# A change to a kernel

A Trainium2 kernel in raw Bass. Each change is traced through the code before it is run; then its result is given, and at the end why.

## The inputs

From the reference program:

~~~python
D_MODEL = 1024
BATCH = 1
SEQ = 1024
DEPTH = 1
DEC_BATCH = 1
DEC_SEQ = 64
PAST_LEN = 128
CHUNK = 64
SB_HEADS = 8
SB_HEAD_DIM = 128
SB_WIDTH = SB_HEADS * SB_HEAD_DIM
Q_BLOCK = 128
HG_HEADS = 8
HG_KEY_DIM = 128
HG_VAL_DIM = 128
HG_KEY_WIDTH = HG_HEADS * HG_KEY_DIM
HG_VAL_WIDTH = HG_HEADS * HG_VAL_DIM
HG_BLOCK = CHUNK // 4
LB_FLOOR = 1e-30
N_EXPERTS = 64
TOP_K = 8
N_GROUPS = 8
TOPK_GROUPS = 4
D_EXPERT = 256
D_SHARED = 256
ROUTE_SCALE = 2.5
EXPERT_BLOCK = 128
NEG_BIG = -1e9
ALPHA = (2 * DEPTH) ** 0.25
BETA = (8 * DEPTH) ** -0.25
LN_EPS = 1e-5
RMS_EPS = 1e-6
IN_SPLITS = (SB_WIDTH, SB_WIDTH, SB_WIDTH, HG_KEY_WIDTH, HG_KEY_WIDTH, HG_VAL_WIDTH, HG_VAL_WIDTH, D_MODEL, D_MODEL)
IN_WIDTH = sum(IN_SPLITS)
kernel_name = "stickbreak_hgrn2_moe_deepnorm_stream"
F32 = jnp.float32
_drawn_inputs = setup_inputs
def setup_inputs(seed: int = 0) -> dict:
    key = jax.random.key(seed)
    ks = jax.random.split(key, 24)
    def nrm(k, shape, scale):
        return jax.random.normal(k, shape, F32) * scale
    col_scale = jnp.asarray(np.concatenate(
        [np.full((s,), BETA if i in (2, 5) else 1.0, np.float32) for i, s in enumerate(IN_SPLITS)]))
    return {
        "x_prompt": nrm(ks[0], (BATCH, SEQ, D_MODEL), 1.0),
        "x_sample": nrm(ks[1], (DEC_BATCH, DEC_SEQ, D_MODEL), 1.0),
        "cache_sb_k": nrm(ks[2], (DEPTH, DEC_BATCH, PAST_LEN, SB_HEADS, SB_HEAD_DIM), 1.0),
        "cache_sb_v": nrm(ks[3], (DEPTH, DEC_BATCH, PAST_LEN, SB_HEADS, SB_HEAD_DIM), BETA),
        "state_hgrn": nrm(ks[4], (DEPTH, DEC_BATCH, HG_HEADS, HG_KEY_DIM, HG_VAL_DIM), 0.5),
        "ln_in_g": 1.0 + nrm(ks[5], (D_MODEL,), 0.02),
        "ln_in_b": nrm(ks[6], (D_MODEL,), 0.02),
        "w_in": nrm(ks[7], (DEPTH, D_MODEL, IN_WIDTH), D_MODEL ** -0.5) * col_scale,
        "w_out": nrm(ks[8], (DEPTH, SB_WIDTH, D_MODEL), SB_WIDTH ** -0.5 * BETA),
        "hg_norm": 1.0 + nrm(ks[9], (DEPTH, HG_VAL_DIM), 0.02),
        "hg_lb_logits": nrm(ks[10], (DEPTH, HG_KEY_WIDTH), 0.1),
        "ln1_g": 1.0 + nrm(ks[11], (DEPTH, D_MODEL), 0.02),
        "ln1_b": nrm(ks[12], (DEPTH, D_MODEL), 0.02),
        "w_router": nrm(ks[13], (DEPTH, D_MODEL, N_EXPERTS), D_MODEL ** -0.5),
        "router_bias": nrm(ks[14], (DEPTH, N_EXPERTS), 0.01),
        "w_exp_gate": nrm(ks[15], (DEPTH, N_EXPERTS, D_MODEL, D_EXPERT), D_MODEL ** -0.5),
        "w_exp_up": nrm(ks[16], (DEPTH, N_EXPERTS, D_MODEL, D_EXPERT), D_MODEL ** -0.5),
        "w_exp_down": nrm(ks[17], (DEPTH, N_EXPERTS, D_EXPERT, D_MODEL), D_EXPERT ** -0.5 * BETA),
        "w_sh_gate": nrm(ks[18], (DEPTH, D_MODEL, D_SHARED), D_MODEL ** -0.5),
        "w_sh_up": nrm(ks[19], (DEPTH, D_MODEL, D_SHARED), D_MODEL ** -0.5),
        "w_sh_down": nrm(ks[20], (DEPTH, D_SHARED, D_MODEL), D_SHARED ** -0.5 * BETA),
        "ln2_g": 1.0 + nrm(ks[21], (DEPTH, D_MODEL), 0.02),
        "ln2_b": nrm(ks[22], (DEPTH, D_MODEL), 0.02),
    }
def setup_inputs(seed=0):
    import zlib
    import numpy as np
    out = dict(_drawn_inputs(seed))
    spreads = {}
    factors = {'cache_sb_k': 3.578, 'state_hgrn': 8.0, 'hg_norm': 3.02, 'ln2_g': 2.749, 'ln2_b': 2.828}
    for name, (base, spread) in spreads.items():
        noise = np.random.default_rng([zlib.crc32(name.encode()), seed]).standard_normal(out[name].shape)
        drawn = base * np.exp(spread * noise) if base else spread * noise
        out[name] = __import__('jax').numpy.asarray(drawn.astype(out[name].dtype))
    for name, factor in factors.items():
        out[name] = (out[name] * factor).astype(out[name].dtype)
    return out
~~~

## The kernel

This version passes the check below. Parts that the changes do not touch are left out, as marked.

~~~python
from contextlib import ExitStack
import concourse.bass as bass
import numpy as np
from concourse import mybir
F32 = mybir.dt.float32
I32 = mybir.dt.int32
U32 = mybir.dt.uint32
F32R = mybir.dt.float32r
ACT = mybir.ActivationFunctionType
ALU = mybir.AluOpType
AX = mybir.AxisListType
P = 128
D = 1024
KT = D // P
# ... lines 15 to 17 left out
HEADS = 8
# ... lines 19 to 26 left out
SCALE = P ** -0.5
# ... lines 28 to 74 left out
def split_high(act, hi, x):
    return act.activation(hi, x, ACT.Copy)
# ... lines 77 to 91 left out
def build(nc, a, o):
    ctx = ExitStack()
    with ctx:
        def sb(name, shape, dt=F32):
            return ctx.enter_context(nc.sbuf_tensor(name, shape, dt))
# ... lines 97 to 105 left out
        before = sb("before", [P, P])
# ... lines 107 to 117 left out
        with ExitStack() as mix_ctx:
            def msb(name, shape, dt=F32):
                return mix_ctx.enter_context(nc.sbuf_tensor(name, shape, dt))
            xT = [msb(name, [P, KT, T], F32R) for name in ("xTh", "xTl")]
            woh, wol = (x[:, :, 0:D] for x in xT)
            with ExitStack() as c2:
# ... lines 124 to 127 left out
                small = c2.enter_context(nc.sbuf_tensor("small", [P, 2], F32))
# ... lines 129 to 139 left out
def constants(nc, ident, ones, before):
    with Phase(nc, "set_up") as (block, (set_up,)):
        @block.gpsimd
        def _(pool):
# ... lines 144 to 147 left out
            pool.affine_select(out=before[:, :], in_=before[:, :], compare_op=ALU.is_ge, fill=0.0, base=-1,
                               pattern=[[1, P]], channel_multiplier=-1).then_inc(set_up, 1)
            pool.affine_select(out=ident[:, :], in_=ident[:, :], compare_op=ALU.not_equal, fill=1.0, base=0,
                               pattern=[[-1, P]], channel_multiplier=1).then_inc(set_up, 1)
            pool.wait_ge(set_up, 5)
class Weights:
    def __init__(self, nc, name):
        self.nc, self.name = nc, name
    def __enter__(self):
        self.stack = ExitStack()
        self.raw = self.stack.enter_context(self.nc.sbuf_tensor(self.name + "_raw", [P, 2, KT, P], F32))
        self.high, self.low = (self.stack.enter_context(self.nc.sbuf_tensor(self.name + n, [P, 2, KT, P], F32R))
# ... lines 160 to 177 left out
class MixerSteps:
    def __init__(self):
        self.list, self.groups, self.last, self.at = [], [], [], {}
# ... lines 181 to 183 left out
        for h in range(HEADS):
            f, i, r = (self.three(x, h) for x in ("hf", "hi", "I"))
            n = self.three("N", h - 1) if h else [None] * 3
# ... lines 187 to 202 left out
        self.tail = self.add(self.three("N", HEADS - 1))
        self.count, done = [], [0, 0]
        for n, (kind, _, _) in enumerate(self.list):
            e = 0 if kind == "N" else n % 2
            done[e] += 1
            self.count.append((e, done[e]))
# ... lines 209 to 212 left out
    def add(self, entries):
        lo = len(self.list)
        for kind, h, i in entries:
            if kind in COLUMNS and i == 0:
                self.groups.append((kind, h))
                self.last.append(None)
            if kind in COLUMNS:
                self.last[self.groups.index((kind, h))] = len(self.list) + 1
            self.at[kind, h, i] = len(self.list)
            self.list.append((kind, h, i))
        return lo, len(self.list)
    def wait_evacuated(self, eng, sems, kind, h, n=3):
        need = {}
        for i in range(n):
            e, c = self.count[self.at[kind, h, i]]
# ... lines 228 to 230 left out
def mixer(nc, a, o, xn_d, st, xT, woh, wol, ps, ident, ones, before, trir, cap, masks, lbc, small, mT_d):
    S = MixerSteps()
    UN = attention_units()
    NU = len(UN)
    LEAD = 3
    NG = len(S.groups)
    base = 4
    Z, C, PB, OH, KE, SU = (0, 1), 2, (0, 1), 2, 3, 4
    XD = np.cumsum([0] + DIFFS).tolist()
    XE = np.cumsum([0] + EXPS).tolist()
    diag = [n for n, u in enumerate(UN) if u[5]]
    with ExitStack() as c:
        def sb(name, shape, dt=F32):
            return c.enter_context(nc.sbuf_tensor(name, shape, dt))
        w = c.enter_context(Weights(nc, "w_mix"))
        qT, kT, rT, bT, kh, tmp, lsa, hg, gh, gs, oT, osbT = (
            sb(n + "_m", [P, T]) for n in "qT kT rT bT kh tmp lsa hg gh gs oT osbT".split())
        hq = sb("hq_m", [P, 2, T])
        rs = hg
        vrow, krow, vi = (sb(n + "_m", [P, NT, P]) for n in "vrow krow vi".split())
        st_ = sb("states_m", [P, 4, P])
        aT, ke = sb("aT_m", [P, 2, P]), sb("ke_m", [P, 2, P])
        ckr, ckT, cv = (sb(n + "_m", [P, P]) for n in "ckr ckT cv".split())
        eb = sb("eb_m", [P, NT])
        with ExitStack() as attention_only:
            z, l = (attention_only.enter_context(nc.sbuf_tensor(n + "_m", [P, b, 512], F32)) for n, b in (("z", 5), ("l", 3)))
            sph, spl = (attention_only.enter_context(nc.sbuf_tensor(n + "_m", [P, 3, 512], F32R)) for n in ("sph", "spl"))
        with ExitStack() as entry_only:
            xr = entry_only.enter_context(nc.sbuf_tensor("xr_m", [P, 4, D], F32))
            g_in, b_in = (entry_only.enter_context(nc.sbuf_tensor(n + "_m", [P, D], F32)) for n in ("g_in", "b_in"))
            tri = entry_only.enter_context(nc.sbuf_tensor("tri", [P, 2, P], F32))
        x, pm = sb("x_m", [P, 2, NL + 1, 256]), sb("pm_m", [P, 2, NL + 1, P])
        qe = sb("qe_m", [P, T])
        epsc, hn = small[:, 0:1], small[:, 1:2]
        with Phase(nc, "arrived0 arrived1 rounded split mm_done act_read dve_read hn_in ck_in cv_in s_in v_out k_out s_out m_out "
                       "z_done abs_done e_done l_done z_copied sp_raw sp_done hi_done lo_done c_done arg_raw arg_done w_done o_done "
                       "osb_copied pa pd diff_done exp_done eb_done qe_exp qe_done x_done p_done masked a_done ke_done ke_copied "
                       "y_done oT_copied su_done s_done sg_done silu_done g_done squares root_ready u_raw merged wo_in wo_high wo_low last_s par_in xr0 xr1 xr2 xr3 var_ready rstd_ready entry_s shift_ready normed scaled xn_ready turned x_high x_low xs0 xs1 xs2 xs3 "
                       "memo built lb_in lb_act lb_dve") as (block, (
                arrived0, arrived1, rounded, split, mm_done, act_read, dve_read, hn_in, ck_in, cv_in, s_in, v_out, k_out, s_out, m_out,
                z_done, abs_done, e_done, l_done, z_copied, sp_raw, sp_done, hi_done, lo_done, c_done, arg_raw, arg_done, w_done, o_done,
                osb_copied, pa, pd, diff_done, exp_done, eb_done, qe_exp, qe_done, x_done, p_done, masked, a_done, ke_done, ke_copied,
                y_done, oT_copied, su_done, s_done, sg_done, silu_done, g_done, squares, root_ready, u_raw, merged, wo_in, wo_high, wo_low, last_s,
                par_in, xr0, xr1, xr2, xr3, var_ready, rstd_ready, entry_s, shift_ready, normed, scaled, xn_ready, turned, x_high, x_low,
                xs0, xs1, xs2, xs3, memo, built, lb_in, lb_act, lb_dve)):
            read = (act_read, dve_read)
            arrived = (arrived0, arrived1)
            x_in, x_out = (xr0, xr1, xr2, xr3), (xs0, xs1, xs2, xs3)
            CONSTANTS = 3 + 3 * NL + 2
            def turned_tile(part, t, b):
                m = rows(t)
                return (part[:, 4 * b:4 * b + 4, t * P:t * P + m],
                        ps[:, 2 * (t % 2) + b, :].rearrange("p (k n) -> p k n", k=4)[:, :, 0:m])
            PA, PD = 7, 5 + NT
            staged = [w.raw[:, 0, :, :].rearrange("p k n -> p (k n)"), w.raw[:, 1, :, :].rearrange("p k n -> p (k n)"),
                      qT[:, 0:D], kT[:, 0:D], rT[:, 0:D], hq[:, HEADS % 2, 0:D],
                      vrow[:, 0:KT, :].rearrange("p t c -> p (t c)"), krow[:, 0:KT, :].rearrange("p t c -> p (t c)")]
            projected = S.last[-1]
            EARLY = 4
            def destination(kind, h, i):
                if kind in ("V", "I", "K"):
                    rowbuf = {"V": vrow, "I": vi, "K": krow}[kind]
                    return rowbuf[:DEC, NT - 1, :] if i == 2 else rowbuf[:, 4 * i:4 * i + 4, :]
                if kind == "X":
                    return ckT[:, :]
                c0, cw = CHUNKS[i]
                if kind == "hq":
                    return hq[:, h % 2, c0:c0 + cw]
                return {"q": qT, "k": kT, "v": rT, "hf": bT, "hi": rT, "hg": hg, "gh": gh, "gs": gs, "N": rs}[kind][:, c0:c0 + cw]
            def source(n):
                kind, h, i = S.list[n]
                bank = 5 + n % 3
                if kind in ("V", "I", "K"):
                    return ps[:DEC, bank, 0:P] if i == 2 else ps[:, bank, :].rearrange("p (t c) -> p t c", t=4)
                if kind == "X":
                    return ps[:, bank, 0:P]
                return ps[:, bank, 0:CHUNKS[i][1]]
            def room_for(eng, kind, h, seen):
                if (kind, h) in seen or h == 0:
                    return
                seen.add((kind, h))
                if kind == "V":
                    eng.wait_ge(v_out, 32 * h)
                if kind == "K":
                    eng.wait_ge(k_out, 32 * h)
                if kind in ("hg", "gh"):
                    eng.wait_ge(merged, h)
                if kind == "gs":
                    eng.wait_ge(m_out, 16 * h)
            @block.sync
            def _(sp):
                def load(g):
# ... lines 323 to 326 left out
                    sp.dma_start(w.raw[:, g % 2, :, :], a["w_in"][0].rearrange("(k p) n -> p k n", p=P)[:, :, c0:c0 + P]) \
                        .then_inc(arrived[g % 2], 16)
# ... lines 329 to 340 left out
                def cache_keys_in(h):
                    if h:
                        sp.wait_ge(mm_done, S.at["X", h - 1, 0] + 1)
                    sp.dma_start(ckr[:, :], a["cache_sb_k"][0, 0, :, h, :]).then_inc(ck_in, 16)
                def cache_values_in(h):
                    if h:
                        sp.wait_ge(o_done, NU * h)
                    sp.dma_start(cv[:, :], a["cache_sb_v"][0, 0, :, h, :]).then_inc(cv_in, 16)
                def merged_out(h):
                    sp.wait_ge(merged, h + 1 if h < HEADS - 1 else HEADS - 1 + len(CHUNKS))
                    sp.dma_start(mT_d[:, h, :], gs[:, :]).then_inc(m_out, 16)
# ... lines 352 to 354 left out
                        sp.wait_ge(x_out[t % 4], 16 * (t // 4))
                        sp.wait_ge(turned, t - 3)
                    src = a["x_prompt"][0, t * P:t * P + m, :] if t < NT - 1 else a["x_sample"][0, :, :]
                    sp.dma_start(xr[:m, t % 4, :], src).then_inc(x_in[t % 4], 16)
                def x_store(t):
                    m = rows(t)
                    sp.wait_ge(xn_ready, t + 1)
                    sp.dma_start(xn_d[t * P:t * P + m, :], xr[:m, t % 4, :]).then_inc(x_out[t % 4], 16)
                x_load(0)
                x_load(1)
                sp.dma_start(g_in[:, :], a["ln_in_g"].partition_broadcast(P)).then_inc(par_in, 16)
                sp.dma_start(b_in[:, :], a["ln_in_b"].partition_broadcast(P)).then_inc(par_in, 16)
                x_load(2)
                load(0)
                x_load(3)
                load(1)
                with nc.allow_non_contiguous_dma(reason="a few numbers, once"):
                    sp.dma_start(hn, a["hg_norm"].rearrange("a c -> c a")).then_inc(hn_in, 16)
                    sp.dma_start(lbc[:, 0, :], a["hg_lb_logits"].rearrange("a (h c) -> c (a h)", c=P)).then_inc(lb_in, 16)
                cache_keys_in(0)
                cache_values_in(0)
                state_in(0)
                for t in range(NT):
                    x_store(t)
                    if t + 4 < NT:
                        x_load(t + 4)
                for g in range(2, NG):
                    load(g)
                    h, i = (g - base) // 9, (g - base) % 9
                    if g >= base and i == 3:
                        S.wait_evacuated(sp, read, "V", h)
                        rows_out(vrow, o[3], o[6], h, v_out)
                        S.wait_evacuated(sp, read, "K", h)
                        rows_out(krow, o[2], o[5], h, k_out)
                        if h:
                            states_out(h - 1)
# ... lines 391 to 401 stand in the diff
                sp.wait_ge(y_done, NT * (HEADS - 1))
                sp.wait_ge(v_out, 32 * HEADS)
                sp.wait_ge(k_out, 32 * HEADS)
                for k in range(HEADS):
                    sp.dma_start(staged[k], a["w_out"][0, k * P:(k + 1) * P, :]).then_inc(wo_in, 16)
                states_out(HEADS - 1)
                merged_out(HEADS - 1)
                sp.wait_ge(v_out, 32 * HEADS)
                sp.wait_ge(k_out, 32 * HEADS)
                sp.wait_ge(s_out, 32 * HEADS)
                sp.wait_ge(m_out, 16 * HEADS)
            @block.tensor
            def _(pe):
                def fill(span):
                    for n in range(*span):
                        kind, h, i = S.list[n]
                        if n >= 3:
                            e, cnt = S.count[n - 3]
                            pe.wait_ge(read[e], cnt)
                        bank = 5 + n % 3
                        if kind in COLUMNS:
                            g = S.groups.index((kind, h))
                            if i == 0:
                                pe.wait_ge(split, g + 1)
                            c0, cw = CHUNKS[i]
                            if n < S.pre[0] + 6:
                                pe.wait_ge(x_low, 2 * -(-(c0 + cw) // P))
                            for k in range(KT):
                                mm = split_product(pe, ps[:, bank, 0:cw], w.high[:, g % 2, k, :], w.low[:, g % 2, k, :],
                                                   xT[0][:, k, c0:c0 + cw], xT[1][:, k, c0:c0 + cw], k == 0, k == KT - 1)
                        elif kind == "N":
                            if i == 0 or h == HEADS - 1:
                                pe.wait_ge(squares, h + 1 + (i if h == HEADS - 1 else 0))
                            c0, cw = CHUNKS[i]
                            mm = pe.matmul(ps[:, bank, 0:cw], ones[:, :], rs[:, c0:c0 + cw], start=True, stop=True)
# ... lines 437 to 446 left out
                        mm.then_inc(mm_done, 1)
                def attention(h):
                    u0 = NU * h
                    def scores(n):
                        bank, j, qa, wd, c0, dg, first, last = UN[n]
# ... lines 452 to 468 left out
                    def sums(n):
# ... lines 470 to 472 left out
                        if n == 0 and h == 0:
                            pe.wait_ge(built, CONSTANTS)
# ... lines 475 to 554 left out
                            else:
                                pe.wait_ge(s_done, j)
                            mm = pe.matmul(ps[:, OH, off:off + m], st_[:, 2 if cn == NT - 1 else cn % 2, :], qe[:, c0:c0 + m],
                                           start=False, stop=True)
                        mm.then_inc(y_done, 1)
                        pe.wait_ge(ke_copied, j + 1)
                        if j:
                            pe.wait_ge(s_done, j)
                        pe.matmul(ps[:, SU, 0:P], ke[:m, j % 2, :], vi[:m, cn, :], start=True, stop=True).then_inc(su_done, 1)
                    fill(S.hgrn[h][0])
                    products(0)
                    for cn in range(NT):
                        if cn + 1 < NT:
                            products(cn + 1)
                        fill(S.hgrn[h][cn + 1])
                        outputs(cn)
                def turn(t):
                    m = rows(t)
                    pe.wait_ge(xn_ready, t + 1)
                    if t >= 2:
                        pe.wait_ge(x_low, 2 * (t - 1))
                    for k in range(KT):
                        mm = pe.transpose(ps[:, 2 * (t % 2) + k // 4, (k % 4) * P:(k % 4) * P + m], xr[:m, t % 4, k * P:(k + 1) * P],
                                          ident[:m, :m])
                    mm.then_inc(turned, 1)
                for t in range(NT):
                    turn(t)
                    if t in (3, 4, 6, 7):
                        n = (3, 4, 6, 7).index(t)
                        fill((n, n + 1))
                fill((4, S.pre[1]))
                for h in range(HEADS):
                    attention(h)
                    hgrn(h)
                fill(S.tail)
# ... lines 590 to 611 stand in the diff
                    act.wait_ge(oT_copied, 3 * (h + 1))
                    act.wait_ge(g_done, 2 * (h + 1))
                    act.activation(rs[:, :], oT[:, :], ACT.Square).then_inc(squares, 1)
                def roots(h):
                    S.wait_evacuated(act, read, "N", h)
                    act.activation(rs[:, :], rs[:, :], ACT.Exp, scale=-0.5).then_inc(root_ready, 1)
                def attention(h):
                    u0 = NU * h
                    def shape(n):
                        j, wd = UN[n][1], UN[n][3]
                        return (P if j < 0 else rows(j)), wd, (u0 + n) % 3
                    def front(n):
                        kr, wd, s = shape(n)
                        lt = l[:kr, s, 0:wd]
                        u = u0 + n
                        act.wait_ge(z_copied, u + 1)
                        if u >= 3:
                            act.wait_ge(lo_done, u - 2)
                        act.activation(lt, z[:kr, u % 5, 0:wd], ACT.Abs).then_inc(abs_done, 1)
                        act.wait_ge(abs_done, u + 1)
                        act.activation(lt, lt, ACT.Exp, scale=-1.0).then_inc(e_done, 1)
                        act.wait_ge(e_done, u + 1)
                        act.activation(lt, lt, ACT.Ln, bias=1.0).then_inc(l_done, 1)
                    def back(n):
                        kr, wd, s = shape(n)
                        u = u0 + n
                        act.wait_ge(arg_done, u + 1)
                        act.activation(z[:kr, u % 5, 0:wd], z[:kr, u % 5, 0:wd], ACT.Exp).then_inc(w_done, 1)
                    def turn(n, *args, **kw):
                        act.activation(*args, **kw).then_inc(pa, 1)
                        act.wait_ge(pa, PA * h + n)
                    for n in range(LEAD):
                        front(n)
                    for n in range(NU + 1):
                        if n + LEAD < NU:
# ... lines 647 to 652 left out
                        if n == 2:
# ... lines 654 to 657 left out
                            turn(2, tmp[:, :], tmp[:, :], ACT.Exp, scale=-1.0)
                            turn(3, tmp[:, :], tmp[:, :], ACT.Ln, bias=1.0)
                        if n == 5:
                            act.wait_ge(pd, PD * h + 1)
                            if h == 0:
                                act.wait_ge(lb_dve, 9)
                            turn(4, tmp[:, :], bT[:, :], ACT.Abs, bias=lbc[:, 2, h:h + 1])
                            turn(5, tmp[:, :], tmp[:, :], ACT.Exp, scale=-1.0)
                            turn(6, tmp[:, :], tmp[:, :], ACT.Ln, bias=1.0)
                        if n == 6 and h:
                            roots(h - 1)
                        if n == 8:
                            act.wait_ge(pd, PD * h + 3)
                            turn(7, kh[:, :], kh[:, :], ACT.Exp, bias=lbc[:, 3, h:h + 1])
                def hgrn(h):
# ... lines 673 to 683 left out
                    def keys_out(cn):
# ... lines 685 to 688 left out
                        act.activation(ke[:m, j % 2, :], ps[:m, KE, 0:P], ACT.Copy).then_inc(ke_copied, 1)
# ... lines 690 to 699 left out
                    for cn in range(NT):
# ... lines 701 to 715 left out
                        if cn in (3, 7, 8):
                            b, width = cn // 4 * 512 if cn < 8 else SEQ, DEC if cn == 8 else 512
                            act.wait_ge(y_done, NT * h + cn + 1)
                            act.activation(oT[:, b:b + width], ps[:, OH, 0:width], ACT.Copy).then_inc(oT_copied, 1)
                def high(t):
                    act.wait_ge(turned, t + 1)
                    for b in range(2):
                        split_high(act, *turned_tile(xT[0], t, b)).then_inc(x_high, 1)
                for t in range(NT):
# ... lines 725 to 728 left out
                    if t >= 2:
                        high(t - 2)
                    act.wait_ge(shift_ready, t + 1)
                    act.activation(xr[:m, t % 4, :], xr[:m, t % 4, :], ACT.Identity, scale=stt[:, 16:17], bias=stt[:, 17:18]).then_inc(normed, 1)
                    if t in (7, 8):
                        evacuate(t - 7, t - 6)
                high(NT - 2)
                high(NT - 1)
                log_set()
                act.wait_ge(lb_dve, 1)
                act.activation(lbc[:, 2, :], lbc[:, 1, :], ACT.Exp).then_inc(lb_act, 1)
                evacuate(2, 6)
                act.wait_ge(lb_dve, 5)
                act.activation(lbc[:, 2, :], lbc[:, 0, :], ACT.Ln, scale=2.0 ** LN_SHIFT).then_inc(lb_act, 1)
                act.wait_ge(lb_dve, 6)
                act.activation(lbc[:, 3, :], lbc[:, 1, :], ACT.Ln).then_inc(lb_act, 1)
# ... lines 745 to 755 left out
                for i, (c0, cw) in enumerate(CHUNKS):
                    evacuate(S.tail[0] + i, S.tail[0] + i + 1)
                    act.wait_ge(act_read, S.count[S.tail[0] + i][1])
                    act.activation(rs[:, c0:c0 + cw], rs[:, c0:c0 + cw], ACT.Exp, scale=-0.5).then_inc(root_ready, 1)
                act.wait_ge(wo_in, 16 * HEADS)
                act.wait_ge(mm_done, projected)
                for k in range(EARLY, HEADS):
                    act.wait_ge(wo_high, k)
                    split_high(act, woh[:, k, :], staged[k]).then_inc(wo_high, 1)
            @block.vector
            def _(dve):
                seen = set()
                def evacuate(lo, hi):
                    for n in range(lo, hi):
                        kind, h, i = S.list[n]
                        if S.count[n][0] != 1:
                            continue
                        dve.wait_ge(mm_done, n + 1)
                        room_for(dve, kind, h, seen)
                        if kind == "q":
                            dve.tensor_scalar(destination(kind, h, i), source(n), SCALE, None, ALU.mult).then_inc(dve_read, 1)
                        else:
                            dve.tensor_copy(destination(kind, h, i), source(n)).then_inc(dve_read, 1)
# ... lines 779 to 967 left out
                def scale(t):
# ... lines 969 to 985 left out
                dve.memset(tri[:, :, :], 1.0).then_inc(memo, 1)
                dve.memset(masks[:, :, :], 1.0).then_inc(memo, 1)
                dve.memset(small[:, 0:1], RMS_EPS).then_inc(memo, 1)
                for t in range(NT):
# ... lines 990 to 992 left out
                    scale(t)
# ... lines 994 to 997 left out
                gain(NT - 1)
                low(NT - 2)
                low(NT - 1)
                lb = Chain(dve, lb_dve)
                dve.wait_ge(lb_in, 16)
                lg = lbc[:, 0, :]
                lb(dve.tensor_tensor(lbc[:, 1, :], lg, lg, ALU.subtract))
                evacuate(2, 6)
                dve.wait_ge(lb_act, 1)
                lb(dve.reciprocal(lbc[:, 0, :], lbc[:, 2, :]))
                lb(dve.tensor_tensor(lbc[:, 0, :], lbc[:, 0, :], lbc[:, 2, :], ALU.mult))
                lb(dve.tensor_tensor(lbc[:, 0, :], lbc[:, 0, :], lbc[:, 0, :], ALU.subtract))
                lb(dve.tensor_scalar(lbc[:, 0, :], lbc[:, 0, :], LB_FLOOR, None, ALU.max))
                lb(dve.tensor_scalar(lbc[:, 1, :], lbc[:, 0, :], -1.0, 1.0, ALU.mult, ALU.add))
                dve.wait_ge(lb_act, 2)
                lb(dve.tensor_scalar(lbc[:, 0, :], lbc[:, 2, :], -LN_SHIFT * LN2, None, ALU.add))
                dve.wait_ge(lb_act, 3)
                lb(dve.tensor_scalar(lbc[:, 2, :], lbc[:, 0, :], -1.0, None, ALU.mult))
                dve.wait_ge(built, CONSTANTS)
                lb(dve.tensor_scalar(cap[:, :], before[:, :], 1e30, -1e30, ALU.mult, ALU.add))
                evacuate(6, S.pre[1])
                silu_queries(0)
                for h in range(HEADS):
                    attention(h)
                    hgrn(h)
                last_merge()
                for k in range(EARLY, HEADS):
                    dve.wait_ge(wo_high, k + 1)
                    split_low(dve, wol[:, k, :], staged[k], woh[:, k, :]).then_inc(wo_low, 1)
            @block.gpsimd
            def _(pool):
                g = 0
                def split_due(done):
                    nonlocal g
                    while g < NG and (g < 2 or S.last[g - 2] <= done):
# ... lines 1033 to 1039 stand in the diff
                def merge(h, i):
                    if i == 0:
                        pool.wait_ge(oT_copied, 3 * (h + 1))
                        pool.wait_ge(g_done, 2 * (h + 1))
                        if h == 0:
                            pool.wait_ge(hn_in, 16)
                        pool.tensor_scalar(gh[:, :], gh[:, :], hn, None, ALU.mult).then_inc(u_raw, 1)
                        pool.wait_ge(u_raw, 3 * h + 1)
                        pool.tensor_tensor(gh[:, :], gh[:, :], oT[:, :], ALU.mult).then_inc(u_raw, 1)
                    if i == 1:
                        pool.wait_ge(root_ready, h + 1)
                        pool.wait_ge(u_raw, 3 * h + 2)
                        pool.tensor_tensor(gh[:, :], gh[:, :], rs[:, :], ALU.mult).then_inc(u_raw, 1)
                    if i == 2:
                        pool.wait_ge(u_raw, 3 * h + 3)
                        pool.tensor_tensor(gs[:, :], gs[:, :], gh[:, :], ALU.add).then_inc(merged, 1)
                def attention(h):
                    u0 = NU * h
                    for n in range(NU):
                        split_due(S.attn[h][max(n - LEAD + 1, 0)][0])
                        j, wd = UN[n][1], UN[n][3]
                        kr = P if j < 0 else rows(j)
                        u = u0 + n
                        s = u % 3
                        pool.wait_ge(sp_done, u + 1)
                        if u >= 3:
                            pool.wait_ge(c_done, u - 1)
                        high, low = sph[:kr, s, 0:wd], spl[:kr, s, 0:wd]
                        pool.tensor_copy(high, l[:kr, s, 0:wd]).then_inc(hi_done, 1)
                        pool.wait_ge(hi_done, u + 1)
                        split_low(pool, low, l[:kr, s, 0:wd], high).then_inc(lo_done, 1)
                        if h and n in (3, 10, 11):
                            merge(h - 1, (3, 10, 11).index(n))
                def hgrn(h):
                    def times(p):
                        c0, cw = PARTS[p]
# ... lines 1076 to 1094 left out
                    for cn in range(NT):
# ... lines 1096 to 1098 left out
                        if cn == 6 and h == HEADS - 1:
                            pool.wait_ge(wo_in, 16 * HEADS)
                            pool.wait_ge(mm_done, projected)
# ... lines 1102 to 1120 left out
                def keep(ap, at, pattern, cm):
                    nonlocal n
                    pool.affine_select(out=ap, in_=ap, compare_op=ALU.is_ge, fill=0.0, base=at, pattern=pattern,
                                       channel_multiplier=cm).then_inc(built, 1)
                    n += 1
                    pool.wait_ge(built, n)
# ... lines 1127 to 1132 left out
                pool.wait_ge(memo, 3)
                keep(tri[:, 0, :], 0, [[-1, P]], 1)
                keep(tri[:, 1, :], -1, [[1, P]], -1)
                pool.tensor_copy(trir[:, :, :], tri[:, :, :]).then_inc(built, 1)
# ... lines 1137 to 1151 left out
def bridge(nc, a, ps, ident, ones, before, st, woh, wol, mT_d, xn_d, h2_d, ys_d, tok_d, plan_d, gates_d, only_d, dest_d, picks_d,
           pairs_d, step_d, limit_d, place, order):
    FILL = SLOTS // P
    with ExitStack() as c:
        def sb(name, shape, dt=F32):
            return c.enter_context(nc.sbuf_tensor(name, shape, dt))
# ... lines 1158 to 1192 left out
        with Phase(nc, "r_in par_in m_in0 m_in1 x_in0 x_in1 m_high m_low mm_done sum_done dve_s var_ready root_ready scaled y_ready "
                       "stored0 stored1 t_done h_copied r_done s_done chosen_done routed pos_done slot_read dest_done sent filled "
                       "w_in g_done u_done sl_done h_done d_done y_left y_right yo0 yo1 pooled cleared spare_out cnt_done ranked ordered planned kept") as (
                block, (r_in, par_in, m_in0, m_in1, x_in0, x_in1, m_high, m_low, mm_done, sum_done, dve_s, var_ready, root_ready,
# ... lines 1197 to 1202 left out
            @block.sync
# ... lines 1204 to 1255 left out
            @block.tensor
            def _(pe):
                def project(t, b):
# ... lines 1259 to 1266 left out
                    mm.then_inc(mm_done, 1)
# ... lines 1268 to 1305 left out
                def gate_up(n):
# ... lines 1307 to 1317 left out
                    for wt, bank, done in ((wg, G, g_done), (wu, U, u_done)):
# ... lines 1319 to 1323 left out
                        mm.then_inc(done, 1)
# ... lines 1325 to 1370 left out
            @block.vector
            def _(dve):
                ch = Chain(dve, dve_s)
                def sums(t):
# ... lines 1375 to 1377 left out
                    for b in range(2):
                        half = y[:m, t % 2, cols(b)]
                        dve.wait_ge(mm_done, 2 * t + b + 1)
# ... lines 1381 to 1386 left out
                def scale(t):
# ... lines 1388 to 1512 left out
                for t in range(NT):
                    sums(t)
                    scale(t)
# ... lines 1516 to 1536 left out
            @block.scalar
            def _(act):
                def evacuate(t):
                    m = rows(t)
                    act.wait_ge(t_done, t + 1)
                    for b in range(2):
                        act.activation(xT[:, 4 * b:4 * b + 4, t * P:t * P + m],
                                       ps[:, TB + b, :].rearrange("p (k n) -> p k n", k=4)[:, :, 0:m], ACT.Copy).then_inc(h_copied, 1)
# ... lines 1545 to 1561 left out
                def rows_out(t):
# ... lines 1563 to 1568 left out
                    act.activation(ys[:m, t % 2, cols(0)], ps[:m, G, :], ACT.Copy).then_inc(y_left, 1)
                    act.wait_ge(d_done, 2 * t + 2)
                    act.activation(ys[:m, t % 2, cols(1)], ps[:m, U, :], ACT.Copy).then_inc(y_right, 1)
                def high(t):
                    m = rows(t)
                    act.wait_ge(m_in[t % 2], 16 * (t // 2 + 1))
                    if t >= 2:
                        act.wait_ge(mm_done, 2 * (t - 1))
                    split_high(act, mh[:, t % 2, :, 0:m], mT[:, t % 2, :, 0:m]).then_inc(m_high, 1)
# ... lines 1578 to 1582 left out
                high(0)
                high(1)
                for t in range(NT):
                    if t >= 1 and t + 1 < NT:
                        high(t + 1)
# ... lines 1588 to 1616 left out
            @block.gpsimd
            def _(pool):
# ... lines 1619 to 1638 left out
                pool.iota(tokens[:, :], pattern=[[P, NT]], base=0, channel_multiplier=1).then_inc(pooled, 1)
                pool.iota(numi[:, :], pattern=[[1, NE]], base=0, channel_multiplier=0).then_inc(pooled, 1)
                pool.iota(rowi[:, :], pattern=[[0, 1]], base=0, channel_multiplier=1).then_inc(pooled, 1)
# ... lines 1642 to 1647 left out
                pool.affine_select(out=earlier[:, :, :], in_=earlier[:, :, :], compare_op=ALU.is_ge, fill=0.0, base=-1,
# ... lines 1649 to 1659 left out
def experts(nc, a, ps, ident, tok_d, h2_d, ys_d, place, order, bufs):
# ... lines 1661 to 1668 left out
    with ExitStack() as c:
        def sb(name, shape, dt=F32):
            return c.enter_context(nc.sbuf_tensor(name, shape, dt))
# ... lines 1672 to 1684 left out
        with Phase(nc, "cleared gu_part gu_sum g_in0 g_in1 u_in0 u_in1 d_in0 d_in1 idx_ready x_in0 x_in1 t_done x_high x_low gh gl uh ul dh dl "
                       "g_done u_done s_done h_s h_high h_done d_done y_ready back_ready w_ready st0 st1 tb_in numbered tb_f tbT_done tab_s sp_s") as (block, (
# ... lines 1687 to 1690 left out
            high, low = (gh, uh, dh), (gl, ul, dl)
            GATE, UP, DOWN = range(3)
            def source(n, e):
                return a[n][0, bass.ds(e, 1), :, :].rearrange("o (k p) n -> p (o k) n", p=P)
            def high_part(act, which, e):
                arrived, raw, hi = ((g_in, wg, wgh), (u_in, wu, wuh), (d_in, wd, wdh))[which]
                act.wait_ge(arrived[e % 2], 16 * (e // 2 + 1))
                if e:
                    act.wait_ge(*((d_done, 2 * upto[e]) if which == DOWN else ((g_done, u_done)[which], e)))
                split_high(act, hi[:, :, :], raw[:, e % 2, :, :]).then_inc(high[which], 1)
            def low_part(dve, which, e):
                raw, hi, lo = ((wg, wgh, wgl), (wu, wuh, wul), (wd, wdh, wdl))[which]
                dve.wait_ge(high[which], e + 1)
                split_low(dve, lo[:, :, :], raw[:, e % 2, :, :], hi[:, :, :]).then_inc(low[which], 1)
# ... lines 1705 to 1713 left out
            @block.sync
            def _(sp):
                names = ("w_exp_gate", "w_exp_up", "w_exp_down")
                expert = {e: e for e in range(STATIC)}
                def load(which, e):
                    arrived, raw = ((g_in, wg), (u_in, wu), (d_in, wd))[which]
                    if e not in expert:
                        expert[e] = sp.value_load(order[0:1, e:e + 1], min_val=0, max_val=NE - 1)
                    sp.dma_start(raw[:, e % 2, :, :], source(names[which], expert[e])).then_inc(arrived[e % 2], 16)
# ... lines 1723 to 1735 left out
            @block.gpsimd
            def _(pool):
                pool.iota(rowi[:, :], pattern=[[0, 1]], base=0, channel_multiplier=1).then_inc(numbered, 1)
# ... lines 1739 to 1776 left out
            @block.tensor
            def _(pe):
# ... lines 1779 to 1789 left out
                def gate_up(e):
                    cap = PLACE_CAP[e]
                    pe.wait_ge(x_low, upto[e + 1])
                    for which, wh, wl, bank, done in ((GATE, wgh, wgl, GB, g_done), (UP, wuh, wul, UB, u_done)):
# ... lines 1794 to 1805 left out
                        mm.then_inc(done, 1)
# ... lines 1807 to 1837 left out
            @block.scalar
            def _(act):
                def x_high_part(e):
                    act.wait_ge(t_done, e + 1)
                    for hi, _, src in transposed(e):
                        split_high(act, hi, src).then_inc(x_high, 1)
                def copy_rows(e):
                    b = e % 2
                    act.activation(wcol[:, b, :], tabw[:, e:e + 1, :].rearrange("p a j -> p (a j)"), ACT.Copy).then_inc(w_ready, 1)
                    act.wait_ge(w_ready, e + 1)
                    for n in range(2 * tiles[e]):
# ... lines 1849 to 1853 left out
                        act.activation(yo[:m, b, j, q * 512:(q + 1) * 512], ps[:m, DB[n], :], ACT.Copy,
                                       scale=wcol[:m, b, j:j + 1]).then_inc(y_ready, 1)
# ... lines 1856 to 1876 left out
            @block.vector
# ... lines 1878 to 1933 left out
def late_slots(nc, tok_d, dest_d, picks_d, pairs_d, step_d, limit_d):
    with ExitStack() as c:
        def sb(name, shape, dt=F32):
            return c.enter_context(nc.sbuf_tensor(name, shape, dt))
# ... lines 1938 to 1941 left out
        pf, df, before = (sb(n, [P, NT * TOPK]) for n in ("lpf", "ldf", "lbefore"))
        hot, prod = sb("lhot", [P, TOPK, NE]), sb("lprod", [P, TOPK, NE])
        with Phase(nc, "lin numbered ldve placed lout", ("lout",)) as (block, (lin, numbered, ldve, placed, lout)):
            @block.sync
# ... lines 1946 to 1950 left out
            @block.vector
# ... lines 1952 to 1974 left out
            @block.tensor
            def _(pe):
                pe.wait_ge(placed, 1)
            @block.scalar
            def _(act):
                act.wait_ge(placed, 1)
            @block.gpsimd
            def _(pool):
                last_slot = pool.to_reg(SLOTS - 1)
                pool.iota(numi[:, :], pattern=[[1, NE]], base=0, channel_multiplier=0).then_inc(numbered, 1)
# ... lines 1985 to 1992 left out
def overflow(nc, a, ps, ident, h2_d, ys_d, tok_d, plan_d, gates_d, only_d, dest_d, picks_d, pairs_d, step_d, limit_d, bufs):
    wg, wu, wd, xg, sl, yo = bufs
    with ExitStack() as c:
        idx = c.enter_context(nc.sbuf_tensor("oidx", [P, 2], U32))
        gr, on, pr = (c.enter_context(nc.sbuf_tensor(n, [P, NE], F32)) for n in ("ogr", "oon", "opr"))
# ... lines 1998 to 2003 left out
        with nc.Fori(0, OVB) as i:
            with nc.If(i < total):
                with Phase(nc, "oin ocl ox ot ocp ogu os oh od osc oy oout", ("ox", "oout")) as (block, (
                        oin, cleared, ox, ot, ocp, ogu, os_, oh, od, osc, oy, oout)):
                    first = NE * CAP + i * P
                    @block.sync
# ... lines 2010 to 2016 left out
                    @block.gpsimd
# ... lines 2018 to 2033 left out
                    @block.tensor
# ... lines 2035 to 2051 left out
                    @block.scalar
                    def _(act):
                        act.wait_ge(ot, 1)
                        act.activation(xgT[:, 0, :, 0:P], ps[:, 0:2, :].rearrange("p b (k n) -> p (b k) n", n=P), ACT.Copy).then_inc(ocp, 1)
                        act.wait_ge(ogu, 1)
                        act.activation(sl[:, 0:2 * P], ps[:, 2, 0:2 * P], ACT.Silu).then_inc(os_, 1)
                    @block.vector
# ... lines 2059 to 2073 left out
def combine(nc, a, o, ys_d, h2_d):
    with ExitStack() as c:
# ... lines 2076 to 2081 left out
        with Phase(nc, "par_in x_in0 x_in1 x_in2 x_in3 x_in4 x_in5 x_in6 x_in7 x_in8 eps_set summed centre spread_ready root_ready inverted "
                       "gained y_ready stored") as (block, (
# ... lines 2084 to 2086 left out
            @block.sync
# ... lines 2088 to 2101 left out
            @block.vector
# ... lines 2103 to 2128 left out
            @block.scalar
            def _(act):
                act.wait_ge(eps_set, 1)
                for t in range(NT):
# ... lines 2133 to 2135 left out
                    act.activation(mean[:m, col], total[:m, col], ACT.Copy, scale=-1.0 / D).then_inc(centre, 1)
                    act.wait_ge(centre, t + 1)
                    act.activation(sq[:m, t % 2, :], ys[:m, t, :], ACT.Square, bias=mean[:m, col], accum_out=spread[:m, col]).then_inc(spread_ready, 1)
                    act.wait_ge(spread_ready, t + 1)
                    act.activation(root[:m, col], spread[:m, col], ACT.Sqrt, scale=1.0 / D, bias=eps[:m, :]).then_inc(root_ready, 1)
# ... lines 2141 to 2158 left out
~~~

## The check

Each version is built for the chip and then run in the instruction-level simulator with its race detector on. The run must end, and the outputs must be finite and agree with the reference within bounds. A version can fail by a data race, a semaphore race, a deadlock, NaN or inf, wrong values, a read of memory that it has not written, or a refusal by the build. The simulator fills memory that was never written with NaN and refuses most reads of bytes that still belong to an earlier tile.

## Change 1, to the kernel above

~~~diff
--- before.py
+++ after.py
@@ -391,11 +391,10 @@
                             state_in(h)
                         if h + 1 < HEADS:
                             cache_keys_in(h + 1)
-                    if g >= base and i == 4:
-                        if h:
-                            merged_out(h - 1)
-                        if h + 1 < HEADS:
-                            cache_values_in(h + 1)
+                    if g >= base and i == (5 if h + 1 < HEADS else 4) and h:
+                        merged_out(h - 1)
+                    if g >= base and i == 6 and h + 1 < HEADS:
+                        cache_values_in(h + 1)
                 sp.wait_ge(split, NG)
                 sp.wait_ge(o_done, NU * HEADS)
                 sp.wait_ge(mm_done, S.at["I", HEADS - 1, 2] + 1)
@@ -590,22 +589,34 @@
             @block.scalar
             def _(act):
                 seen = set()
+                rounded_next = base
                 def log_set():
                     act.preload_act_table_set("natural_log_exp_and_others")
+                def round_weights(done):
+                    nonlocal rounded_next
+                    while rounded_next < NG and S.last[rounded_next - 2] <= done:
+                        g = rounded_next
+                        act.wait_ge(arrived[g % 2], 16 * (g // 2 + 1))
+                        act.wait_ge(mm_done, S.last[g - 2])
+                        split_high(act, w.high[:, g % 2, :, :], w.raw[:, g % 2, :, :]).then_inc(rounded, 1)
+                        rounded_next += 1
                 def evacuate(lo, hi):
                     for n in range(lo, hi):
-                        kind, h, i = S.list[n]
-                        if S.count[n][0] != 0:
-                            continue
-                        act.wait_ge(mm_done, n + 1)
-                        if kind == "N":
-                            act.activation(destination(kind, h, i), source(n), ACT.Ln, scale=1.0 / P, bias=epsc).then_inc(act_read, 1)
-                            continue
-                        room_for(act, kind, h, seen)
-                        if kind == "q":
-                            act.activation(destination(kind, h, i), source(n), ACT.Copy, scale=SCALE).then_inc(act_read, 1)
-                        else:
-                            act.activation(destination(kind, h, i), source(n), ACT.Copy).then_inc(act_read, 1)
+                        evacuate_one(n)
+                        round_weights(n + 1)
+                def evacuate_one(n):
+                    kind, h, i = S.list[n]
+                    if S.count[n][0] != 0:
+                        return
+                    act.wait_ge(mm_done, n + 1)
+                    if kind == "N":
+                        act.activation(destination(kind, h, i), source(n), ACT.Ln, scale=1.0 / P, bias=epsc).then_inc(act_read, 1)
+                        return
+                    room_for(act, kind, h, seen)
+                    if kind == "q":
+                        act.activation(destination(kind, h, i), source(n), ACT.Copy, scale=SCALE).then_inc(act_read, 1)
+                    else:
+                        act.activation(destination(kind, h, i), source(n), ACT.Copy).then_inc(act_read, 1)
                 def sigmoid(out, in_):
                     act.activation(out, in_, ACT.Sigmoid).then_inc(sg_done, 1)
                 def squares_of(h):
@@ -1033,7 +1044,8 @@
                         pool.wait_ge(arrived[g % 2], 16 * (g // 2 + 1))
                         if g >= 2:
                             pool.wait_ge(mm_done, S.last[g - 2])
-                        pool.tensor_copy(w.high[:, g % 2, :, :], w.raw[:, g % 2, :, :]).then_inc(rounded, 1)
+                        if g < base:
+                            pool.tensor_copy(w.high[:, g % 2, :, :], w.raw[:, g % 2, :, :]).then_inc(rounded, 1)
                         pool.wait_ge(rounded, g + 1)
                         split_low(pool, w.low[:, g % 2, :, :], w.raw[:, g % 2, :, :], w.high[:, g % 2, :, :]).then_inc(split, 1)
                         g += 1
~~~

### Trace

1. The hunks, in order.
- Sync queue: `merged_out(h - 1)` moves from i == 4 to i == 5, except in the last head. `cache_values_in(h + 1)` moves from i == 4 to i == 6. Semaphores are merged, m_out, o_done, cv_in; buffers are gs and cv.
- Scalar queue: a new counter `rounded_next = base` (4) and `round_weights`. It reads `w.raw[:, g % 2]`, writes `w.high[:, g % 2]`, waits on arrived and mm_done, and increments rounded.
- `evacuate` is split into `evacuate_one` plus a call of `round_weights(n + 1)`.
- Pool queue: the copy raw to high, with its increment of rounded, stays only for g < 4. The wait on rounded and `split_low` stay for every g.

2. Operands. `split_high` is `act.activation(hi, x, ACT.Copy)` from F32 SBUF to F32R SBUF, and this engine already writes `woh` from `staged[k]` that way. Shapes are [P, KT, P] on both sides. No buffer is added. The rewritten evacuation keeps its arguments, and `continue` becomes `return`, so a "N" entry still reaches `round_weights`, including entries of the other parity. Legality closes.

3. Do the bytes of w.high stay ordered from g = 4 on? The write of slot g % 2 follows `act.wait_ge(mm_done, S.last[g - 2])`. The matmuls of group g - 2 began after `pe.wait_ge(split, g + 1)` for their own group, so Pool's `split_low` of g - 2, which read high and raw of that slot, is complete as well. The raw bytes follow `arrived[g % 2] >= 16 * (g // 2 + 1)`: for g = 4, 48 on arrived0 (loads 0, 2, 4); for g = 5, 48 on arrived1. Pool's read of high follows rounded >= g + 1. For g >= 5 that count needs the ACT increment for g, because ACT issues its increments in group order on a strict FIFO queue. These data accesses close, provided that rounded means what it says at the changeover.

4. Can raw be overwritten while ACT reads it? The guard inside `load(g)` stands in lines 323 to 326, left out. If it rests on split, then split for g follows rounded g + 1, hence follows the ACT read. Nothing printed contradicts this.

5. Progress on the sync queue. ACT now blocks in the middle of evacuation until load(g) has landed. After group i = 3 of a head, ACT needs the load at i = 5; with the old placement `merged_out(h - 1)` stood after load i = 4 and before it, and needed `merged >= h`, which Pool reaches at unit 11 of attention(h). The new placement puts load i = 5 first. ACT needs load i = 6 only after the last chunk of group i = 4. Which kind sits at i = 4 is set by lines 187 to 202, left out. If it is gs, its evacuation already waits for `m_out >= 16 * h`. The last head has only i = 0 to 4 if 4 + 9 * 7 + 5 = 72 groups hold, so 4 is its final place there. The move is consistent.

6. The cache values. `cache_values_in(h + 1)` waits for `o_done >= NU * (h + 1)`, the end of attention(h) on PE. Load i = 7 then stands behind it, and ACT wants that after group i = 5. Whether group i = 5 lies wholly after the attention units is not printed. WAR on cv is still held by o_done, and readers still have cv_in. No cycle is shown.

7. Pool against ACT. At unit n Pool calls `split_due(S.attn[h][max(n - LEAD + 1, 0)][0])`, so it may block on rounded for a group whose g - 2 ended in the fill of unit n - 3 or earlier. ACT runs front(n) in its iteration n - 3, and that needs `lo_done >= u - 2`, meaning Pool units up to n - 3. Pool at unit n has finished unit n - 1. ACT can therefore go on to that fill's evacuation and its rounding. The exact place of evacuate in that loop is in lines 647 to 652, left out; no cycle follows from the printed part.

8. The changeover from Pool to ACT on rounded. Pool increments it for g = 0, 1, 2, 3, giving 4. ACT increments it from g = 4. Pool's wait for g = 3 is `rounded >= 4`, meant to be met by its own copy. Question: is ACT's increment for g = 4 ordered after Pool's copy for g = 3?
ACT's waits for g = 4 are `arrived[0] >= 48` and `mm_done >= S.last[2]`. Pool's copy for g = 3 waits for `arrived[1] >= 32` and `mm_done >= S.last[1]`. Neither ACT wait names rounded or split.

9. Could mm_done imply it? Only if PE has passed `pe.wait_ge(split, 4)` before entry S.last[2], that is, if groups 2 and 3 interleave in the list. The printed places give hints. `n < S.pre[0] + 6` treats the first six entries specially, and fills of entries 0 to 3 happen amid the turns at t = 3, 4, 6, 7. Two slots of w allow two open groups, so groups 0 and 1 interleave over entries 0 to 5, giving S.last = 5 and 6. From entry 6 on, the plain form is `three(kind, h)`, with all chunks of one kind together, so S.last[2] is about 9 and group 3 starts later. The defining lines 181 to 183 are left out, so this is an inference. Under it, mm_done = 9 requires split = 3 only, and thus rounded = 3.

10. Could the load imply it? Load 4 reuses the raw slot of group 2, so its guard needs group 2 to be split, count 3. It follows load 3 in issue on the same queue, but the Trainium skill's DMA page says that completion is not FIFO per issuing engine. Even a landed load 3 would not show that Pool's copy of it had finished. ACT's earlier queue holds evacuations of entries before 9, which need only mm_done.

11. The failing schedule: rounded = 3, group 2 split and multiplied to entry 9, load 4 landed, Pool's copy for g = 3 still running. ACT copies group 4 and raises rounded to 4. Pool's `pool.wait_ge(rounded, 4)` passes on ACT's increment, and `split_low` for g = 3 reads `w.high[:, 1]` while Pool's own copy may be unfinished. The Trainium skill's GPSIMD page says that completion gates only what waits on the semaphore, so the wait carries meaning. The schedule is unlikely in time, yet nothing orders it away, and two engines' increments can meet the same wait.

12. Comparison with another shared counter. wo_high goes from an earlier part (k < EARLY) to ACT, which first runs `act.wait_ge(wo_high, k)` with k = 4. That wait orders ACT's first increment after all the earlier ones. The new code has no such wait on rounded before g = 4. For g >= 5 all later increments are ACT's own, so the fault is confined to the single boundary at count 4.

13. Weighing. Deadlock through the sync queue is possible only through unseen lines, and the moved calls appear to avoid it. The data hazard at g = 3 is a consequence of the ambiguous wait, so the wait is met first. The forecast is a semaphore race on rounded at the changeover from Pool's group 3 to ACT's group 4; it would be excused only if the unseen list interleaves groups 2 and 3.

Verdict before the run: it fails with a semaphore race (chance of passing: 27 in 100).

### Result

The version failed with a semaphore race.

~~~text
SemaphoreRace: Activation (I-9133) increments semaphore 103:rounded from 4 to 5 and is not ordered after Pool (I-14976)'s wait for it >= 4, which can be met by Pool (I-14974) (incremented it to 4) and also by this update: on hardware the wait may pass after either.
~~~

## Trying a fix

Steps 8 to 12 found it: Pool's wait for `rounded` >= 4 is group 3's, and Activation's 4-to-5 increment is group 4's. ACT needs an edge from Pool's fourth increment. `act.wait_ge(rounded, g)` in `round_weights` supplies it, as `wo_high` already does.

~~~diff
--- before.py
+++ after.py
@@ -599,4 +599,5 @@
                         act.wait_ge(arrived[g % 2], 16 * (g // 2 + 1))
                         act.wait_ge(mm_done, S.last[g - 2])
+                        act.wait_ge(rounded, g)
                         split_high(act, w.high[:, g % 2, :, :], w.raw[:, g % 2, :, :]).then_inc(rounded, 1)
                         rounded_next += 1
~~~

For g = 4 the wait puts ACT's increment after all four Pool increments that Pool's wait counts, which makes it safe. From g = 5 it asks only for ACT's own earlier increments. The new risk is a deadlock if Pool's group 3 copy needs ACT beyond group 2; likely not, since PE's group 3 needs that copy as well. A stall behind the moved sync calls, resting on left-out lines, could still appear. Chance of passing: 83 in 100.

The patched version passed the check.

The pass confirms that `act.wait_ge(rounded, g)` cures the race without a deadlock; the patched version was not run on a chip. At g = 4 the wait gives up any overlap of ACT's copy with Pool's group 3 copy. From g = 5 it names ACT's own earlier increments, order that the message did not ask for; a wait at g = 4 alone was not run. The forecast's deadlock worry rested on left-out lines.

## Why change 1 failed

An increment that a wait for at least a count did not count is safe when it is ordered after that wait, or after the increments that the wait counted. This is how the race check judges a semaphore. In the passing kernel Pool made every increment of `rounded` and followed each with its own wait, so program order gave both.

On a chip the wait could pass early. Stale data is not settled: Pool's copy and `split_low` cover the same partitions, hence the same Q7 cores, and the Trainium skill's GPSIMD page states the stale read for a different core.

The trace in hindsight. Steps 8, 10, 11 and 12 decided it and hold on the missing order. Step 9's S.last[2] of about 9 rests on left-out lines 181 to 183; the run confirms that the order is missing, not that number. Steps 4 to 7 rested partly on left-out lines; the patched version keeps the moved sync calls and the ACT rounding and ends in the simulator, so no deadlock shows there. Step 11's copy may be unfinished as a whole, but each Q7 core reads only what it wrote itself, so the data hazard that step 13 draws from it stays open.

To carry over. When a change hands part of one semaphore's increments to another engine, check that the new engine's first increment is ordered after each wait that counts only the old engine's increments, or after the increments which that wait counts; if neither holds, add a wait there or use a separate semaphore.
